# A change to a kernel

A Trainium2 kernel in raw Bass. Each change is traced through the code before it is run; then its result is given, and at the end why.

## The inputs

From the reference program:

~~~python
D_MODEL = 2048
BATCH = 1
SEQ = 256
DEPTH = 2
CHUNK = 64
D_MIX = D_MODEL
N_MIXERS = 4
GROUP_W = D_MIX // N_MIXERS
LRU_HEADS = 4
LRU_BLOCK = GROUP_W // LRU_HEADS
LRU_CONV = 4
LRU_C = 8.0
SCONV_W = 3
GLA_HEADS = 4
GLA_DK = GROUP_W // (2 * GLA_HEADS)
GLA_DV = GROUP_W // GLA_HEADS
GLA_RANK = 16
GLA_TAU = 16.0
ATT_HEADS = 4
ATT_HD = GROUP_W // ATT_HEADS
ATT_PREV_CHUNKS = 8
ATT_BAND = ATT_PREV_CHUNKS + 1
REL_CLIP = 256
N_GROUPS = 4
EXPERTS_PER_GROUP = 4
N_EXPERTS = N_GROUPS * EXPERTS_PER_GROUP
TOP_K = 2
D_EXPERT = D_MODEL // 4
LN_EPS = 1e-5
RMS_EPS = 1e-6
DN_ALPHA = (2 * DEPTH) ** 0.25
DN_BETA = (8 * DEPTH) ** -0.25
IN_SPLITS = (GROUP_W, GROUP_W,
             GROUP_W, GROUP_W, GROUP_W,
             GLA_HEADS * GLA_DK, GLA_HEADS * GLA_DK, GROUP_W, GROUP_W, GLA_RANK,
             GROUP_W, GROUP_W, GROUP_W)
D_IN = sum(IN_SPLITS)
SPLIT_POINTS = tuple(int(p) for p in np.cumsum(IN_SPLITS)[:-1])
~~~

The reference program's inputs, by name, type and shape:

~~~text
x: float32 [1, 256, 2048]
ln0_g: float32 [2048]
ln0_b: float32 [2048]
w_in: float32 [2, 2048, 5648]
conv_a_w: float32 [2, 4, 512]
conv_a_b: float32 [2, 512]
lru_wa: float32 [2, 4, 128, 128]
lru_ba: float32 [2, 512]
lru_wx: float32 [2, 4, 128, 128]
lru_bx: float32 [2, 512]
lru_lam: float32 [2, 512]
conv_b_w: float32 [2, 3, 512]
gla_wa2: float32 [2, 16, 256]
gla_ba2: float32 [2, 256]
gla_norm_w: float32 [2, 512]
att_rel_bias: float32 [2, 4, 513]
w_out: float32 [2, 2048, 2048]
ln1_g: float32 [2, 2048]
ln1_b: float32 [2, 2048]
w_rg: float32 [2, 2048, 4]
b_rg: float32 [2, 4]
w_re: float32 [2, 2048, 16]
b_re: float32 [2, 16]
w_gate: float32 [2, 16, 2048, 512]
w_up: float32 [2, 16, 2048, 512]
w_down: float32 [2, 16, 512, 2048]
ln2_g: float32 [2, 2048]
ln2_b: float32 [2, 2048]
~~~

## The kernel

This version passes the check below. Parts that the changes do not touch are left out, as marked.

~~~python
from contextlib import ExitStack
import numpy as np
import concourse.bass as bass
from concourse import mybir
F32 = mybir.dt.float32
F32R = mybir.dt.float32r
I32 = mybir.dt.int32
U32 = mybir.dt.uint32
ALU = mybir.AluOpType
ACT = mybir.ActivationFunctionType
AX = mybir.AxisListType
P = 128
BLK = 32
KB = 256
BIG = 3.0e38
NEG = -1.0e30
W_IN = [("cqk", 2560), ("ax", 0), ("cv", 3072), ("dq", 4112), ("dk", 4624), ("cg", 3584), ("dv", 5136),
        ("ag", 512), ("bc", 1536), ("bh", 2048), ("bb", 1024)]
TOKEN_MAJOR = ("cv", "dv")
C_A = 4096
RANK = 16
MIX_K = (8, 0, 12, 4)
ROWS = {"conv_a_w": (0, 16), "conv_a_b": (16, 4), "lru_ba": (20, 4), "lru_bx": (24, 4), "lru_lam": (28, 4),
        "conv_b_w": (32, 12), "gla_ba2": (44, 2), "gla_norm_w": (46, 4)}
NROWS = 50
class Signal:
    def __init__(self, sem, per_layer):
        self.sem, self.per_layer = sem, per_layer
    def at(self, layer, k):
        return layer * self.per_layer + k
def trunk(nc, x, ln0_g, ln0_b, w_in, conv_a_w, conv_a_b, lru_wa, lru_ba, lru_wx, lru_bx, lru_lam, conv_b_w,
          gla_wa2, gla_ba2, gla_norm_w, att_rel_bias, w_out, ln1_g, ln1_b, w_rg, b_rg, w_re, b_re,
          w_gate, w_up, w_down, ln2_g, ln2_b, out):
    _, T, D = x.shape
    L, E = w_gate.shape[0], w_gate.shape[1]
    F = w_gate.shape[3]
    KD = D // P
    KF = F // P
    NT = T // P
    CH = 64
    HEADS = 4
    G = w_rg.shape[2]
    NR = G + E
    NB_MAX = 2 * T // BLK + E
    N_IN = len(W_IN)
    N_OUT = D // 512
    NQ = 4 * (N_IN + N_OUT)
    UNITS = 6
    AHEAD = 3
    SLOTS = 9
    PER_E = 6
    FIXED = 2
    assert NQ % UNITS == 0 and T == 256 and D == 2048 and F == 512
    ALPHA = float((2 * L) ** 0.25)
    LN_EPS, RMS_EPS = 1e-5, 1e-6
    LRU_C, TAU = 8.0, 16.0
    ctx = ExitStack()
    with ctx:
        def sb(name, shape, dt=F32):
            return ctx.enter_context(nc.sbuf_tensor(name, shape, dt))
        def semaphore(name):
            return ctx.enter_context(nc.semaphore(name))
        def signal(name, per_layer):
            return Signal(semaphore(name), per_layer)
        h = sb("h", [P, NT, D])
        room_at = (nc.sbuf_base + 31) // 32 * 32
        room = sb("room", [P, 184 * KB])
        ring_at, arena_at = room_at, room_at + 96 * 1024
        SLOT_KIB = (64, 80, 112, 0, 16, 128, 32, 48, 96)
        def part(name, shape, at):
            return nc.alloc_sbuf_tensor_at(name, shape, F32R, offset=at)
        def area(kib, words):
            return room[:, (96 + kib) * KB:(96 + kib) * KB + words]
        def unit(kib):
            return area(kib, 1024)
        def late(kib, words):
            return room[:, (64 + kib) * KB:(64 + kib) * KB + words]
        def blocks(ap, n):
            return ap.rearrange("p (b t) -> p b t", b=n)
# ... lines 80 to 88 left out
        c_qk, a_qT, b_c = unit(48), unit(48), unit(48)
        c_aT, c_wa2 = area(52, T), area(53, 256)
        c_wca = area(54, KD * 32).rearrange("p (k r) -> p k r", k=KD)
        c_sq, b_p = unit(52), unit(52)
        a_PT = blocks(area(52, HEADS * 384), HEADS)
        c_bcum, c_t1 = area(56, 512), area(58, 512)
        c_rs, b_cv = unit(56), unit(56)
        c_qd, c_ki, c_ke = area(60, 512), area(62, 512), area(64, 512)
        r_g, a_H = unit(60), area(62, 1024)
        r_x, a_kT, b_h = unit(66), unit(66), unit(66)
        r_w = area(70, 1024).rearrange("p (m h j) -> p m h j", m=2, h=HEADS)
        r_d = unit(70)
        c_keT = area(74, 512).rearrange("p (t c) -> p t c", t=NT)
        c_scT = blocks(unit(76), 8)
        a_P = blocks(area(74, HEADS * 384), HEADS)
        c_v, c_g = unit(80), unit(80)
        c_state = area(84, 3 * 256).rearrange("p (n b v) -> p n b v", n=3, b=2)
        a_v = unit(84)
        mix_at = {8: (80, 84), 0: (70, 74), 12: (0, 4), 4: (8, 12)}
        mix_hi = {k: part(f"mix_hi_{k}", [P, 4, T], arena_at + a * 1024) for k, (a, _) in mix_at.items()}
        mix_lo = {k: part(f"mix_lo_{k}", [P, 4, T], arena_at + b * 1024) for k, (_, b) in mix_at.items()}
        gb = area(48, 2 * D).rearrange("p (m n) -> p m n", m=2)
        wr = area(64, KD * 32).rearrange("p (k n) -> p k n", k=KD)
        hT_r = area(66, KD * T).rearrange("p (k t) -> p k t", k=KD)
        lgp = area(82, T)
        h_k = area(66, NT * D).rearrange("p (t k q) -> p t k q", t=NT, k=KD)
        xrow, xe, yraw = area(64, 512), area(85, 512), area(48, 512)
        place, place_2 = area(50, T), area(51, T)
        rows = area(52, 4 * T).rearrange("p (r t) -> p r t", r=4)
        wide = area(74, D)
        hmid, sgate, hmT = area(56, P), area(56, 2 * P)[:, P:2 * P], area(57, P)
        hot = area(87, NT * BLK).rearrange("p (t s) -> p t s", t=NT)
        block_iota = area(87, 3 * BLK)[:, 2 * BLK:3 * BLK]
        slot_col = area(87, 3 * BLK + 1)[:, 3 * BLK:3 * BLK + 1]
        par_rows = area(60, P)
        ident, ones, before, anti = sb("ident", [P, P]), sb("ones", [P, P]), sb("before", [P, P]), sb("anti", [P, P])
        causal = sb("causal", [P, P])
        lo_row, hi_row = sb("lo_row", [1, P]), sb("hi_row", [1, P])
        par = sb("par", [P, L, NROWS])
        cs, csn = sb("cs", [P, L, 4]), sb("csn", [P, L, 4])
        sp = sb("sp", [P, 4, L * 4])
        lnc = sb("lnc", [P, 1 + 2 * L, 2, KD])
        fold = sb("fold", [P, 32])
        desc = sb("desc", [P, 4])
        iota = sb("iota", [P, BLK])
        limits = sb("limits", [P, T // BLK - 1])
        slot_of = sb("slot_of", [P, 1])
        stats = sb("stats", [P, NT, 4, 6])
        mv = sb("mv", [P, NT, 2])
        rstd = sb("rstd", [P, NT, 2])
        sums, shift, eps_col = sb("sums", [P, 5]), sb("shift", [P, 2]), sb("eps_col", [P, 1])
        nmax, rsum = sb("nmax", [P, 2, HEADS]), sb("rsum", [P, 2, HEADS])
        blast = sb("blast", [P, 8])
        br = sb("br", [P, NR])
        def small(at, shape):
            n = int(np.prod(shape))
            ap = area(83, 512)[:, at:at + n]
            if len(shape) == 2:
                return ap.rearrange("p (a b) -> p a b", b=shape[1])
            return ap.rearrange("p (a b c) -> p a b c", b=shape[1], c=shape[2])
# ... lines 149 to 153 left out
        gval, wts = small(288, (NT, 1)), small(290, (2, NT, 1))
        M = small(294, (3, NT, 16))
        pos, pos12 = small(390, (NT, 16)), small(422, (2, NT, 1))
        tab = small(426, (3, 16))
        total = small(474, (1, 1))
        key, expert_at, tabf = small(0, (1, 16))[:, 0, :], small(16, (1, 16))[:, 0, :], small(80, (3, 16))
        sorted_by = lgp.rearrange("p (e n) -> p e n", e=16)
        table_by = xe.rearrange("p (r e n) -> p r e n", r=2, e=16)
        t32 = sb("t32", [P, 2, NT, 16])
        hot_2 = sb("hot_2", [P, 2, NT, BLK])
        over = sb("over", [P, 16, T // BLK - 1])
        carry = sb("carry", [P, 1])
        tabi = sb("tabi", [P, 5, 16], I32)
        first_key = sb("first_key", [P, 16])
        ps = ctx.enter_context(nc.psum_tensor("ps", [P, 8, 512], F32))
        def banks(b, n):
            return ps[:, b:b + n, :].rearrange("p b n -> p (b n)")
        def w_raw(i):
            return room[:, i * 2048:i * 2048 + 2048].rearrange("p (k n) -> p k n", k=4)
        def slot_words(u):
            at = SLOT_KIB[u % SLOTS] * KB
            return room[:, at:at + 4096]
        def unit_gu(u):
            return slot_words(u).rearrange("p (m k n) -> p m k n", m=2, k=4)
        def unit_down(u):
            return slot_words(u).rearrange("p (f n) -> p f n", f=2)
        w_loaded = [semaphore(f"w_loaded_{i}") for i in range(UNITS)]
        w_rounded, w_split, w_used = (signal(n, NQ) for n in ("w_rounded", "w_split", "w_used"))
        unit_loaded = [semaphore(f"unit_loaded_{s}") for s in range(SLOTS)]
        x_loaded = [[semaphore(f"x_loaded_{t}{i}") for i in range(2)] for t in range(NT)]
        par_loaded, lnc_loaded, lnc0_loaded = semaphore("par_loaded"), semaphore("lnc_loaded"), semaphore("lnc0_loaded")
        small_loaded, bias_loaded = signal("small_loaded", 16 * 5), signal("bias_loaded", 16)
        pads_ready = semaphore("pads_ready")
        router_loaded = signal("router_loaded", 16 * 4)
        lru_loaded = signal("lru_loaded", 16 * 2)
        gb_in_loaded = semaphore("gb_in_loaded")
        gb1_loaded = signal("gb1_loaded", 32)
        stored = semaphore("stored")
        consts = semaphore("consts")
        par_T, par_ready = semaphore("par_T"), semaphore("par_ready")
        sp_in, sp_exp, cs_ready = semaphore("sp_in"), semaphore("sp_exp"), semaphore("cs_ready")
        eps_ready, std0_ready, shift_ready = semaphore("eps_ready"), signal("std0_ready", 1), signal("shift_ready", 1)
        var_ready, std_ready = semaphore("var_ready"), semaphore("std_ready")
        xn_ready = [semaphore(f"xn_ready_{t}") for t in range(NT)]
        xnT_done, hT_act, hT_dve = (semaphore(n) for n in ("xnT_done", "hT_act", "hT_dve"))
        h_ready = semaphore("h_ready")
        hT_rounded, hT_split = signal("hT_rounded", 4), signal("hT_split", 4)
        z_evac = signal("z_evac", 2 * (N_IN - 1))
        out_first, res_add = signal("out_first", 1), signal("res_add", 2 * N_OUT)
        att_scores, att_max, att_exp, att_prob = (signal(n, 1) for n in ("att_scores", "att_max", "att_exp", "att_prob"))
        att_pT, att_pTs, att_o, att_done = (signal(n, 1) for n in ("att_pT", "att_pTs", "att_o", "att_done"))
        ca_done, ca_evac, la_done, la_abs, la_ln, bc_ready = (
            signal(n, 1) for n in ("ca_done", "ca_evac", "la_done", "la_abs", "la_ln", "bc_ready"))
        exps_ready, qk_ready, sc_zero = (signal(n, 1) for n in ("exps_ready", "qk_ready", "sc_zero"))
        ke_T, ke_evac, gsc_done, gsc_evac = (signal(n, 1) for n in ("ke_T", "ke_evac", "gsc_done", "gsc_evac"))
        kv_done, state_ready, go_done, sq_ready, ms_done, ms_sqrt, rs_done, gla_done = (
            signal(n, 1) for n in ("kv_done", "state_ready", "go_done", "sq_ready", "ms_done", "ms_sqrt", "rs_done",
                                   "gla_done"))
        u_ready, gates_done, gates_free, at_ready, om_ready, mult_ready, lru_done = (
            signal(n, 1) for n in ("u_ready", "gates_done", "gates_free", "at_ready", "om_ready", "mult_ready",
                                   "lru_done"))
        mixb_ready = signal("mixb_ready", 2)
        mix_rounded, mix_split = signal("mix_rounded", 4), signal("mix_split", 4)
        lgp_done, lgp_ready = signal("lgp_done", 1), signal("lgp_ready", 1)
        fold_ready = semaphore("fold_ready")
        logits_done, ex_in, ex_ready, m_ready, ranks_done, tab_ready = (
            signal(n, 1) for n in ("logits_done", "ex_in", "ex_ready", "m_ready", "ranks_done", "tab_ready"))
        affine_done, hk_ready = signal("affine_done", 1), signal("hk_ready", NT)
        spread_done, spread_ready, wts_ready = (signal(n, 1) for n in ("spread_done", "spread_ready", "wts_ready"))
        first_hot, first_gathered, first_rows, first_turned = (
            signal(n, 1) for n in ("first_hot", "first_gathered", "first_rows", "first_turned"))
        hot_ready, xrow_done, xrow_ready, xT_done, xe_ready, gu_done, sg_ready, hm_ready, hmT_done, hmT_ready = (
            semaphore(n) for n in ("hot_ready", "xrow_done", "xrow_ready", "xT_done", "xe_ready", "gu_done",
                                   "sg_ready", "hm_ready", "hmT_done", "hmT_ready"))
        y_done, y_ready, place_ready, sc_done, added = (
            semaphore(n) for n in ("y_done", "y_ready", "place_ready", "sc_done", "added"))
        gu_half, y_half = semaphore("gu_half"), semaphore("y_half")
        block = ctx.enter_context(nc.Block())
        def expert_row(eng, row, e):
            lo, hi = {0: (1, T // BLK), 1: (0, 4096), 2: (0, E - 1), 3: (1, 4096), 4: (1, NB_MAX)}[row]
            return eng.value_load(tabi[0:1, row, bass.ds(e, 1)], min_val=lo, max_val=hi)
        def bank_order(head):
            return (head % 2) * 2 + head // 2
        def load_parameters(eng, l):
            for name, ap in (("conv_a_w", conv_a_w), ("conv_b_w", conv_b_w)):
                r0, n = ROWS[name]
                eng.dma_start(par_rows[l * NROWS + r0:l * NROWS + r0 + n, :],
                              ap[l].rearrange("k (b c) -> (k b) c", c=P)).then_inc(par_loaded, 16)
            for name, ap in (("conv_a_b", conv_a_b), ("lru_ba", lru_ba), ("lru_bx", lru_bx), ("lru_lam", lru_lam),
                             ("gla_ba2", gla_ba2), ("gla_norm_w", gla_norm_w)):
                r0, n = ROWS[name]
                eng.dma_start(par_rows[l * NROWS + r0:l * NROWS + r0 + n, :],
                              ap[l].rearrange("(b c) -> b c", c=P)).then_inc(par_loaded, 16)
        @block.sync
        def _(eng):
            def load_quarter(l, n):
                s, q = n // 4, n % 4
                if s < N_IN:
                    c0 = W_IN[s][1]
                    src = w_in[l, :, c0:c0 + 512].rearrange("(p k) n -> p k n", k=KD)[:, 4 * q:4 * q + 4, :]
                else:
                    c0, k0 = (s - N_IN) * 512, MIX_K[q]
                    src = w_out[l, :, c0:c0 + 512].rearrange("(k p) n -> p k n", p=P)[:, k0:k0 + 4, :]
                if n >= UNITS:
                    eng.wait_ge(w_used.sem, w_used.at(l, n - UNITS + 1))
                eng.dma_start(w_raw(n % UNITS), src).then_inc(w_loaded[n % UNITS], 16)
            def load_entry(l):
                if l:
                    last_block = expert_row(eng, 3, E - 1)
                    eng.wait_ge(gu_done, last_block)
                for n in range(2):
# ... lines 265 to 282 left out
            def load_vectors(g, b):
                for m, v in enumerate((g, b)):
                    eng.dma_start(gb_in[:, m, :], v.rearrange("(o n) -> o n", o=1).to_broadcast([P, D])
                                  ).then_inc(gb_in_loaded, 16)
# ... lines 287 to 291 left out
            for l in range(L):
# ... lines 293 to 311 left out
                for m, v in enumerate((ln1_g, ln1_b)):
                    eng.dma_start(gb[:, m, :], v[l:l + 1].to_broadcast([P, D])).then_inc(gb1_loaded.sem, 16)
                def weights(w, e):
                    if e < FIXED:
                        return w[l, e]
                    return w.rearrange("l e a b -> (l e) a b")[bass.ds(l * E + number, 1)].rearrange("o a b -> (o a) b")
                for u in range(PER_E * E):
                    e, i = u // PER_E, u % PER_E
                    if e >= FIXED and i == 0:
                        number = expert_row(eng, 2, e)
                    if u >= SLOTS:
                        if u == SLOTS:
                            eng.wait_ge(tab_ready.sem, tab_ready.at(l, 1))
                        if u == SLOTS or (u - SLOTS) % PER_E == 0:
                            last_block = expert_row(eng, 3, (u - SLOTS) // PER_E)
# ... lines 327 to 346 left out
                else:
                    eng.wait_ge(y_done, expert_row(eng, 3, E - 1))
                    load_vectors(ln2_g[l], ln2_b[l])
            for t in range(NT):
# ... lines 351 to 353 left out
        def var_count(n, t):
            return NT * n + t + 1 - n // 2
# ... lines 356 to 386 left out
            def affine(vectors):
                for t in range(NT):
                    eng.tensor_tensor(h[:, t, :], h[:, t, :], vectors[:, 0, :], ALU.mult)
                eng.drain()
                for t in range(NT):
                    eng.tensor_tensor(h[:, t, :], h[:, t, :], vectors[:, 1, :], ALU.add).then_inc(h_ready, 1)
# ... lines 393 to 399 left out
        def _(eng):
            def round_w(l, n):
                if n >= 4:
                    eng.wait_ge(w_used.sem, w_used.at(l, n - 3))
                eng.wait_ge(w_loaded[n % UNITS], 16 * (l * (NQ // UNITS) + n // UNITS + 1))
                eng.activation(w_hi[n % 4][:], w_raw(n % UNITS), ACT.Copy).then_inc(w_rounded.sem, 1)
            def root(n, t):
                eng.wait_ge(var_ready, var_count(n, t))
                eng.activation(rstd[:, t, 0:1], rstd[:, t, 1:2], ACT.Sqrt).then_inc(std_ready, 1)
            def transposed(n, c, dst):
                eng.wait_ge(xnT_done, n * 8 + c + 1)
                for k in (2 * c, 2 * c + 1):
                    last = eng.activation(dst[:, k, :], ps[:, c, (k % 2) * T:(k % 2) * T + T], ACT.Identity,
                                          bias=lnc[:, n, 1, k:k + 1], scale=lnc[:, n, 0, k:k + 1])
                last.then_inc(hT_act, 1)
            def entry(l):
                def rounded(q):
                    eng.wait_ge(hT_dve, 8 * l + q + 1)
                    eng.activation(hT_hi[:, 4 * q:4 * q + 4, :], hT[:, 4 * q:4 * q + 4, :], ACT.Copy
                                   ).then_inc(hT_rounded.sem, 1)
                transposed(2 * l, 0, hT)
                transposed(2 * l, 2, hT)
                eng.drain()
                rounded(0)
                transposed(2 * l, 4, hT)
                if l == 0:
                    round_w(0, 1)
                eng.drain()
                rounded(1)
                transposed(2 * l, 6, hT)
                round_w(l, 2)
                eng.drain()
                rounded(2)
                rounded(3)
# ... lines 434 to 445 left out
            for l in range(L):
                def rounds(first, end):
                    for n in range(first, end):
                        round_w(l, n)
                def evacuate(s, dst, func=ACT.Copy, scale=1.0):
                    b = 2 * (s % 2)
                    eng.wait_ge(w_used.sem, w_used.at(l, 4 * s + 4))
                    for i in range(2):
                        eng.activation(dst[:, i * 512:i * 512 + 512], ps[:, b + i, :], func, scale=scale
                                       ).then_inc(z_evac.sem, 1)
# ... lines 456 to 539 left out
                def round_mix(k):
                    eng.activation(mix_hi[k][:], mixT[:, k:k + 4, :], ACT.Copy).then_inc(mix_rounded.sem, 1)
# ... lines 542 to 554 left out
                for t in range(NT):
                    root(2 * l + 1, t)
                if l == 0:
                    eng.wait_ge(lnc_loaded, 16 * 4 * L)
                for c in range(0, 8, 2):
                    transposed(2 * l + 1, c, hT_r)
                eng.wait_ge(lgp_done.sem, lgp_done.at(l, 1))
                eng.activation(lgp, ps[:, 0, 0:T], ACT.Copy).then_inc(lgp_ready.sem, 1)
                for t in range(NT):
                    eng.activation(h_k[:, t], h[:, t, :].rearrange("a (p k) -> a k p", k=KD), ACT.Copy
                                   ).then_inc(hk_ready.sem, 1)
                eng.wait_ge(ex_in.sem, ex_in.at(l, 1))
                eng.activation(ex, ex, ACT.Exp).then_inc(ex_ready.sem, 1)
                def copy_of(done, count, dst, b, ready):
                    eng.wait_ge(done, count)
                    eng.activation(dst, ps[:, b, 0:dst.shape[1]], ACT.Copy).then_inc(ready, 1)
                copy_of(first_gathered.sem, first_gathered.at(l, 1), xrow, 3, first_rows.sem)
                eng.wait_ge(affine_done.sem, affine_done.at(l, 1))
                eng.wait_ge(spread_done.sem, spread_done.at(l, 1))
                eng.activation(rows.rearrange("p r t -> p (r t)"), banks(4, 2), ACT.Copy).then_inc(spread_ready.sem, 1)
                eng.wait_ge(tab_ready.sem, tab_ready.at(l, 1))
                g0, nb = expert_row(eng, 1, 0), expert_row(eng, 4, 0)
                with eng.Fori(0, nb) as j:
                    g = g0 + j
                    eng.wait_ge(gu_done, g + 1)
                    eng.activation(sgate, ps[:, 0, 0:P], ACT.Silu).then_inc(sg_ready, 1)
                    copy_of(xrow_done, g + 1, xrow, 3, xrow_ready)
                    copy_of(hmT_done, g + 1, hmT, 1, hmT_ready)
                    copy_of(y_done, g + 1, yraw, 2, y_ready)
                if l + 1 < L:
                    for n in range(2):
                        round_w(l + 1, n)
                eng.activation(sums[:, 4:5], eps_col[:], ACT.Sqrt)
                for c in range(4):
                    eng.wait_ge(added, (g0 + nb + l) * 8 + c + 17)
                    eng.activation(wide[:, c * 512:c * 512 + 512], h[:, 0, c * 512:c * 512 + 512], ACT.Copy, accum_out=sums[:, c:c + 1])
                eng.drain()
                eng.activation(xrow[:, 0:4], sums[:, 0:4], ACT.Copy, scale=-1.0 / D, accum_out=shift[:, 0:1])
                eng.drain()
                eng.activation(wide, h[:, 0, :], ACT.Square, bias=shift[:, 0:1], accum_out=sums[:, 4:5])
                eng.drain()
                eng.activation(rstd[:, 0, 0:1], sums[:, 4:5], ACT.Sqrt, bias=eps_col[:], scale=1.0 / D
                               ).then_inc(std0_ready.sem, 1)
                eng.wait_ge(shift_ready.sem, shift_ready.at(l, 1))
                eng.activation(h[:, 0, :], h[:, 0, :], ACT.Identity, bias=shift[:, 1:2], scale=rstd[:, 0, 1:2]
                               ).then_inc(xn_ready[0], 1)
                root(2 * l + 2, 1)
                if l + 1 < L:
                    entry(l + 1)
        @block.tensor
        def _(eng):
            def turn(n, early):
                def part(c, t):
                    for k in (2 * c, 2 * c + 1):
                        o = (k % 2) * T + t * P
                        last = eng.transpose(ps[:, c, o:o + P], h[:, t, k:D:KD], ident[:])
                    return last
                eng.wait_ge(xn_ready[0], n + 1)
                for c in early:
# ... lines 614 to 621 left out
            for l in range(L):
                def project(s, first, end):
# ... lines 624 to 626 left out
                    for q in range(first, end):
# ... lines 628 to 631 left out
                        for o in range(2 if name in TOKEN_MAJOR else 4):
                            for k in range(4):
                                kk = 4 * q + k
                                hi, lo = w_hi[n % 4][:, k, :], w_lo[n % UNITS][:, k, :]
                                for j, (x_, w_) in enumerate(((hT_hi, hi), (hT_hi, lo), (hT_lo, hi))):
                                    opens, ends = kk == 0 and j == 0, kk == KD - 1 and j == 2
                                    if name in TOKEN_MAJOR:
# ... lines 639 to 755 left out
                for c in range(N_OUT):
# ... lines 757 to 762 left out
                    def half(q, t):
                        n, k0 = 4 * s + q, MIX_K[q]
                        if t == 0:
                            eng.wait_ge(w_split.sem, w_split.at(l, n + 1))
                        for k in range(4):
                            hi, lo = w_hi[n % 4][:, k, :], w_lo[n % UNITS][:, k, :]
                            for j, (m, w) in enumerate(((mix_hi[k0], hi), (mix_hi[k0], lo), (mix_lo[k0], hi))):
                                last = eng.matmul(ps[:, b + t, :], m[:, k, t * P:t * P + P], w,
                                                  start=(q == 0 and k == 0 and j == 0), stop=(q == 3 and k == 3 and j == 2))
                        return last
# ... lines 773 to 805 left out
                eng.matmul(ps[:, 1, 32:48], ones[:], M[:, 2, 1, :], start=False, stop=True).then_inc(ranks_done.sem, 1)
                def gather(ready, count, done):
                    eng.wait_ge(ready, count)
                    for t in range(NT):
                        for c in range(4):
                            r0 = BLK * c
                            last = eng.matmul(ps[r0:r0 + BLK, 3, :], hot[:, t, :],
                                              h_k[:, t, 4 * c:4 * c + 4, :],
                                              start=(t == 0), stop=(t == NT - 1), tile_position=(0, r0))
                    last.then_inc(done, 1)
                def turn_rows(ready, count, done):
                    eng.wait_ge(ready, count)
                    for q in range(4):
                        last = eng.transpose(ps[:, 3, q * P:q * P + P], xrow[:, q * P:q * P + P], ident[:])
                    last.then_inc(done, 1)
                def scatter(g, t):
                    if t == 0:
                        eng.wait_ge(place_ready, g + l + 1)
                        eng.wait_ge(y_ready, g + 1)
                    for c in range(4):
                        r0 = BLK * c
                        eng.wait_ge(added, (g + l) * 8 + 4 * t + c + 13)
                        eng.matmul(ps[:, 4 + c, :], place[r0:r0 + BLK, t * P:t * P + P], yraw[r0:r0 + BLK, :],
                                   start=True, stop=True, tile_position=(r0, 0)).then_inc(sc_done, 1)
                def expert_block(g, first_unit, period):
                    def loaded(u):
                        per_layer = len(range(u % SLOTS, PER_E * E, SLOTS))
                        eng.wait_ge(unit_loaded[u % SLOTS], period * 64 + 32 * (per_layer * l + u // SLOTS + 1))
                    eng.wait_ge(xe_ready, g + l + 1)
                    for i in range(4):
                        u = first_unit + i
                        loaded(u)
                        for k in range(4):
                            x0 = (4 * k + i) * BLK
                            for c in range(4):
                                r0 = BLK * c
                                last = eng.matmul(ps[r0:r0 + BLK, 0, 0:2 * P], xe[:, x0:x0 + BLK],
                                                  unit_gu(u)[:, :, k, c * P:c * P + P],
                                                  start=(i == 0 and k == 0), stop=(i == 3 and k == 3), tile_position=(0, r0))
                        if i == 1:
                            last.then_inc(gu_half, 1)
                    last.then_inc(gu_done, 1)
                    gather(hot_ready, g + l + 1, xrow_done)
                    scatter(g, 0)
                    eng.wait_ge(hm_ready, g + 1)
                    eng.transpose(ps[:, 1, 0:P], hmid, ident[:]).then_inc(hmT_done, 1)
                    turn_rows(xrow_ready, g + 1, xT_done)
                    eng.wait_ge(hmT_ready, g + 1)
                    for f in range(KF):
                        u = first_unit + 4 + f // 2
                        if f % 2 == 0:
                            loaded(u)
                        for c in range(4):
                            r0 = BLK * c
                            last = eng.matmul(ps[r0:r0 + BLK, 2, :], hmT[:, BLK * f:BLK * f + BLK],
                                              unit_down(u)[:, f % 2, c * 512:c * 512 + 512],
                                              start=(f == 0), stop=(f == KF - 1), tile_position=(0, r0))
# ... lines 863 to 865 left out
                    last.then_inc(y_done, 1)
                eng.wait_ge(hk_ready.sem, hk_ready.at(l, NT))
                gather(first_hot.sem, first_hot.at(l, 1), first_gathered.sem)
                turn_rows(first_rows.sem, first_rows.at(l, 1), first_turned.sem)
                eng.wait_ge(wts_ready.sem, wts_ready.at(l, 1))
                for i in range(2):
# ... lines 872 to 875 left out
                last.then_inc(spread_done.sem, 1)
                eng.wait_ge(tab_ready.sem, tab_ready.at(l, 1))
                g0, nb = expert_row(eng, 1, 0), expert_row(eng, 4, 0)
                def expert(e, first_unit, period):
                    n, g1 = expert_row(eng, 0, e), expert_row(eng, 1, e)
                    with eng.Fori(0, n) as j:
                        expert_block(g1 + j, first_unit, period)
                with eng.Fori(0, E // 3) as period:
                    for i in range(3):
                        expert(period * 3 + i, PER_E * i, period)
                expert(E - 1, PER_E * (E - 1), 0)
                for t in range(NT):
                    scatter(g0 + nb, t)
                if l + 1 < L:
                    turn(2 * l + 2, range(4))
        @block.vector
        def _(eng):
            def tt(o, a, b, op):
                return eng.tensor_tensor(o, a, b, op)
            def ts(o, a, s1, s2, op0, op1=None):
                return eng.tensor_scalar(o, a, s1, s2, op0, op1) if op1 is not None else eng.tensor_scalar(o, a, s1, None, op0)
            def split_w(l, n):
                eng.wait_ge(w_rounded.sem, w_rounded.at(l, n + 1))
                tt(w_lo[n % UNITS][:], w_raw(n % UNITS), w_hi[n % 4][:].bitcast(F32), ALU.subtract
                   ).then_inc(w_split.sem, 1)
            def variance(t, eps):
                eng.drain()
                eng.bn_aggr(mv[:, t, :], stats[:, t, :, :].rearrange("p c s -> p (c s)"))
                eng.drain()
                ts(rstd[:, t, 1:2], mv[:, t, 1:2], eps, None, ALU.add).then_inc(var_ready, 1)
            def normalize(n, t):
                eng.wait_ge(std_ready, var_count(n, t))
                eng.reciprocal(rstd[:, t, 1:2], rstd[:, t, 0:1])
                eng.drain()
                ts(h[:, t, :], h[:, t, :], mv[:, t, 0:1], rstd[:, t, 1:2], ALU.subtract, ALU.mult).then_inc(xn_ready[t], 1)
            def transposed(n, c, dst):
                eng.wait_ge(xnT_done, n * 8 + c + 1)
                for k in (2 * c, 2 * c + 1):
                    last = ts(dst[:, k, :], ps[:, c, (k % 2) * T:(k % 2) * T + T], lnc[:, n, 0, k:k + 1],
                              lnc[:, n, 1, k:k + 1], ALU.mult, ALU.add)
                last.then_inc(hT_dve, 1)
            def entry(l):
                def rest(q):
                    eng.wait_ge(hT_rounded.sem, hT_rounded.at(l, q + 1))
                    tt(hT_lo[:, 4 * q:4 * q + 4, :], hT[:, 4 * q:4 * q + 4, :], hT_hi[:, 4 * q:4 * q + 4, :].bitcast(F32),
                       ALU.subtract).then_inc(hT_split.sem, 1)
                transposed(2 * l, 1, hT)
                transposed(2 * l, 3, hT)
                if l == 0:
                    split_w(0, 0)
                eng.drain()
                rest(0)
                transposed(2 * l, 5, hT)
                eng.drain()
                rest(1)
                split_w(l, 1)
                transposed(2 * l, 7, hT)
                eng.drain()
                rest(2)
                split_w(l, 2)
                rest(3)
            def pads():
                eng.memset(c_wa2, 0.0)
                eng.memset(c_wca[:, :, RANK:32], 0.0).then_inc(pads_ready, 1)
# ... lines 940 to 982 left out
            for l in range(L):
                def splits(first, end):
                    for n in range(first, end):
                        split_w(l, n)
                def column(name, i):
                    return par[:, l, ROWS[name][0] + i:ROWS[name][0] + i + 1]
# ... lines 989 to 1014 left out
                tt(c_t1.rearrange("p (n c) -> p n c", c=CH), bc3[:, :, CH - 1:CH].to_broadcast([P, 8, CH]), bc3,
                   ALU.subtract).then_inc(bc_ready.sem, 1)
                splits(10, 11)
                eng.wait_ge(exps_ready.sem, exps_ready.at(l, 1))
# ... lines 1019 to 1028 left out
                def tap(d):
                    for b in range(4):
                        last = eng.scalar_tensor_tensor(u[:, b, d:T], xin[:, b, 0:T - d],
                                                        column("conv_a_w", (3 - d) * 4 + b), u[:, b, d:T],
                                                        ALU.mult, ALU.add)
                    return last
# ... lines 1035 to 1113 left out
                def rest_mix(n, k):
                    eng.wait_ge(mix_rounded.sem, mix_rounded.at(l, n))
                    tt(mix_lo[k][:], mixT[:, k:k + 4, :], mix_hi[k][:].bitcast(F32), ALU.subtract
                       ).then_inc(mix_split.sem, 1)
# ... lines 1118 to 1144 left out
                def residual(c, t):
                    sl = h[:, t, c * 512:c * 512 + 512]
                    eng.scalar_tensor_tensor(sl, sl, ALPHA, ps[:, 2 * ((N_IN + c) % 2) + t, :], ALU.mult, ALU.add
                                             ).then_inc(res_add.sem, 1)
                    eng.drain()
                    eng.bn_stats(stats[:, t, c, :], sl)
# ... lines 1151 to 1174 left out
                def first_of(dst, rank, vals, top):
                    rows_of = [P, NT, 5, 4]
                    eng.tensor_reduce(top, vals, AX.X, ALU.max)
                    eng.drain()
                    tt(rank, vals, top.to_broadcast(rows_of), ALU.is_equal)
                    eng.drain()
                    tt(rank, rank, desc[:].rearrange("p (o u n) -> p o u n", o=1, u=1).to_broadcast(rows_of), ALU.mult)
                    eng.drain()
                    eng.tensor_reduce(rkm, rank, AX.X, ALU.max)
                    eng.drain()
                    tt(dst, rank, rkm.to_broadcast(rows_of), ALU.is_equal)
                    eng.drain()
# ... lines 1187 to 1195 left out
                tt(M[:, 2], M[:, 0], M[:, 1], ALU.add).then_inc(m_ready.sem, 1)
                tt(ex[:, :, 0:4], lg[:, :, 0, :], top_1[:, :, 0, :].to_broadcast([P, NT, 4]), ALU.subtract)
                tt(gap.rearrange("p t (g o) -> p t g o", o=1), top_2[:, :, 1:5, :], top_1[:, :, 1:5, :], ALU.subtract)
                eng.drain()
                tt(gap, gap, oh_1[:, :, 0, :], ALU.mult)
                eng.drain()
                eng.tensor_reduce(ex[:, :, 4:5], gap, AX.X, ALU.add).then_inc(ex_in.sem, 1)
                eng.wait_ge(ranks_done.sem, ranks_done.at(l, 1))
                tt(over[:], ps[:, 1, 32:48].rearrange("p (e o) -> p e o", o=1).to_broadcast([P, 16, T // BLK - 1]),
                   limits[:].rearrange("p (o n) -> p o n", o=1).to_broadcast([P, 16, T // BLK - 1]), ALU.is_gt)
                eng.drain()
                eng.tensor_reduce(tab[:, 0, :], over[:], AX.X, ALU.add)
# ... lines 1208 to 1217 left out
                eng.drain()
                eng.scalar_tensor_tensor(pos, tab[:, 1:2, :].to_broadcast([P, NT, 16]), float(BLK),
                                         ps[:, 1, 0:NT * 16].rearrange("p (t e) -> p t e", t=NT), ALU.mult, ALU.add)
                eng.tensor_copy(block_iota, iota[:])
# ... lines 1222 to 1225 left out
                eng.drain()
                def mark(ready):
                    tt(hot_2[:], block_iota.rearrange("p (o u s) -> p o u s", o=1, u=1).to_broadcast([P, 2, NT, BLK]),
                       pos12.to_broadcast([P, 2, NT, BLK]), ALU.is_equal)
                    eng.drain()
                    tt(hot, hot_2[:, 0], hot_2[:, 1], ALU.add).then_inc(ready, 1)
                    ts(block_iota, block_iota, float(BLK), None, ALU.add)
                    eng.drain()
                mark(first_hot.sem)
                eng.tensor_reduce(expert_at, sorted_by, AX.X, ALU.add)
                ts(tab[:, 1, :], tab[:, 1, :], carry[:], None, ALU.add)
                eng.tensor_copy(tab[:, 2, :], iota[:, 0:16])
                eng.tensor_reduce(total[:, 0, :], tab[:, 0, :], AX.X, ALU.add)
                eng.drain()
                tt(sorted_by, expert_at.rearrange("p (o n) -> p o n", o=1).to_broadcast([P, 16, 16]),
                   iota[:, 0:16].rearrange("p (e o) -> p e o", o=1).to_broadcast([P, 16, 16]), ALU.is_equal)
                eng.drain()
                for r0, r1 in ((0, 2), (2, 3)):
                    n = r1 - r0
                    tt(table_by[:, 0:n], tab[:, r0:r1].rearrange("p r (o e) -> p r o e", o=1).to_broadcast([P, n, 16, 16]),
                       sorted_by.rearrange("p (o n) e -> p o n e", o=1).to_broadcast([P, n, 16, 16]), ALU.mult)
                    eng.drain()
                    eng.tensor_reduce(tabf[:, r0:r1], table_by[:, 0:n], AX.X, ALU.add)
                    eng.drain()
                eng.tensor_copy(tabi[:, 0:3, :], tabf)
                eng.tensor_copy(tabi[:, 4, 0:1], total[:, 0, :])
                tt(carry[:], carry[:], total[:, 0, :], ALU.add)
                tt(tabi[:, 3, :], tabf[:, 0, :], tabf[:, 1, :], ALU.add).then_inc(tab_ready.sem, 1)
                eng.wait_ge(ex_ready.sem, ex_ready.at(l, 1))
                eng.tensor_reduce(gval, ex[:, :, 0:4], AX.X, ALU.add)
                ts(wts[:, 1], ex[:, :, 4:5], 1.0, None, ALU.add)
                eng.drain()
                eng.scalar_tensor_tensor(gval, gval, ALPHA, wts[:, 1], ALU.mult, ALU.mult)
                eng.drain()
                eng.reciprocal(wts[:, 0], gval)
                eng.drain()
                tt(wts[:, 1], wts[:, 0], ex[:, :, 4:5], ALU.mult).then_inc(wts_ready.sem, 1)
                def take_rows(done, count):
                    g_, b_ = (lnc[:, 2 * l + 1, i, :].rearrange("p (c q o) -> p q c o", q=4, o=1).to_broadcast([P, 4, 4, BLK])
                              for i in range(2))
                    x4 = xe.rearrange("p (q c s) -> p q c s", q=4, c=4)
                    eng.wait_ge(done, count)
                    tt(x4, ps[:, 3, :].rearrange("p (q c s) -> p q c s", q=4, c=4), g_, ALU.mult)
                    eng.drain()
                    tt(x4, x4, b_, ALU.add).then_inc(xe_ready, 1)
                def add_block(g, t):
                    for c in range(4):
                        eng.wait_ge(sc_done, (g + l) * 8 + 4 * t + c + 1)
                        sl = h[:, t, c * 512:c * 512 + 512]
                        tt(sl, sl, ps[:, 4 + c, :], ALU.add).then_inc(added, 1)
                eng.wait_ge(gb1_loaded.sem, gb1_loaded.at(l, 32))
                eng.wait_ge(hk_ready.sem, hk_ready.at(l, NT))
                tt(h[:, 0, :], h[:, 0, :], gb[:, 0, :], ALU.mult)
                take_rows(first_turned.sem, first_turned.at(l, 1))
                tt(h[:, 1, :], h[:, 1, :], gb[:, 0, :], ALU.mult)
                tt(h[:, 0, :], h[:, 0, :], gb[:, 1, :], ALU.add)
                eng.drain()
                tt(h[:, 1, :], h[:, 1, :], gb[:, 1, :], ALU.add).then_inc(affine_done.sem, 1)
                eng.wait_ge(first_gathered.sem, first_gathered.at(l, 1))
                mark(hot_ready)
                eng.wait_ge(spread_ready.sem, spread_ready.at(l, 1))
                eng.memset(place, 0.0).then_inc(place_ready, 1)
                eng.tensor_copy(slot_col, slot_of[:])
                eng.drain()
                eng.wait_ge(tab_ready.sem, tab_ready.at(l, 1))
                g0, nb = expert_row(eng, 1, 0), expert_row(eng, 4, 0)
                with eng.Fori(0, nb) as j:
                    g = g0 + j
                    eng.wait_ge(sg_ready, g + 1)
                    tt(hmid, sgate, ps[:, 0, P:2 * P], ALU.mult).then_inc(hm_ready, 1)
                    add_block(g, 0)
                    take_rows(xT_done, g + 1)
                    add_block(g, 1)
                    eng.scalar_tensor_tensor(place, rows[:, 0, :], slot_col, rows[:, 2, :], ALU.is_equal, ALU.mult)
                    eng.scalar_tensor_tensor(place_2, rows[:, 1, :], slot_col, rows[:, 3, :], ALU.is_equal, ALU.mult)
                    eng.drain()
                    tt(place, place, place_2, ALU.add).then_inc(place_ready, 1)
                    ts(slot_col, slot_col, float(BLK), None, ALU.add)
                    mark(hot_ready)
                for t in range(NT):
                    add_block(g0 + nb, t)
                eng.drain()
                for c in range(N_OUT):
                    eng.bn_stats(stats[:, 1, c, :], h[:, 1, c * 512:c * 512 + 512])
                variance(1, LN_EPS / ALPHA ** 2)
                eng.wait_ge(std0_ready.sem, std0_ready.at(l, 1))
                eng.reciprocal(rstd[:, 0, 1:2], rstd[:, 0, 0:1])
                eng.drain()
                tt(shift[:, 1:2], shift[:, 0:1], rstd[:, 0, 1:2], ALU.mult).then_inc(shift_ready.sem, 1)
                normalize(2 * l + 2, 1)
                if l + 1 < L:
                    eng.drain()
# ... lines 1318 to 1327 left out
_INS = ['x', 'ln0_g', 'ln0_b', 'w_in', 'conv_a_w', 'conv_a_b', 'lru_wa', 'lru_ba', 'lru_wx', 'lru_bx', 'lru_lam',
        'conv_b_w', 'gla_wa2', 'gla_ba2', 'gla_norm_w', 'att_rel_bias', 'w_out', 'ln1_g', 'ln1_b', 'w_rg', 'b_rg',
        'w_re', 'b_re', 'w_gate', 'w_up', 'w_down', 'ln2_g', 'ln2_b']
def kernel(**inputs):
    import numpy as _np
    import concourse.bacc as _bacc
    from concourse import mybir as _mybir
    from concourse.bass_utils import run_bass_kernel_spmd as _run
    nc = _bacc.Bacc("TRN2", target_bir_lowering=False, num_devices=1)
    arrays, args = {}, []
    for name in _INS:
        a = _np.ascontiguousarray(inputs[name])
        arrays[f"in_{name}_dram"] = a
        args.append(nc.dram_tensor(f"in_{name}_dram", a.shape, _mybir.dt.from_np(a.dtype), kind="ExternalInput").ap())
    args.append(nc.dram_tensor("out_0_dram", inputs["x"].shape, _mybir.dt.float32, kind="ExternalOutput").ap())
# ... lines 1343 to 1346 left out
~~~

## The check

Each version is built for the chip and then run in the instruction-level simulator with its race detector on. The run must end, and the outputs must be finite and agree with the reference within bounds. A version can fail by a data race, a semaphore race, a deadlock, NaN or inf, wrong values, a read of memory that it has not written, or a refusal by the build. The simulator fills memory that was never written with NaN and refuses most reads of bytes that still belong to an earlier tile. The race detector takes semaphore waits and drains, with what follows from them, as order. Queue order serves between TensorE's matmuls and transposes, except in the row-tile case below; on another engine it does not order a compute instruction's write after an earlier compute instruction's read, whatever the distance. It also counts as data races, when nothing orders them, two engines on one PSUM bank and 32-partition quadrant, reads included; two matmuls from different row tiles of one tiling mode into one bank and quadrant; and two Pool instructions in which different Q7 cores both read or both write the same 16 partitions, the cores being counted from each operand's start partition. A wait on an engine's compute instruction covers its earlier compute instructions. Most reads of SBUF or PSUM bytes last written under another tensor's name are refused, padding included.

## Change 1, to the kernel above

~~~diff
--- before.py
+++ after.py
@@ -116,7 +116,7 @@
         place, place_2 = area(50, T), area(51, T)
         rows = area(52, 4 * T).rearrange("p (r t) -> p r t", r=4)
         wide = area(74, D)
-        hmid, sgate, hmT = area(56, P), area(56, 2 * P)[:, P:2 * P], area(57, P)
+        hmid, sgate, hmT = area(82, P), area(82, 2 * P)[:, P:2 * P], area(87, 2 * P)[:, P:2 * P]
         hot = area(87, NT * BLK).rearrange("p (t s) -> p t s", t=NT)
         block_iota = area(87, 3 * BLK)[:, 2 * BLK:3 * BLK]
         slot_col = area(87, 3 * BLK + 1)[:, 3 * BLK:3 * BLK + 1]
@@ -163,7 +163,7 @@
         hot_2 = sb("hot_2", [P, 2, NT, BLK])
         over = sb("over", [P, 16, T // BLK - 1])
         carry = sb("carry", [P, 1])
-        tabi = sb("tabi", [P, 5, 16], I32)
+        tabi = sb("tabi", [P, 6, 16], I32)
         first_key = sb("first_key", [P, 16])
         ps = ctx.enter_context(nc.psum_tensor("ps", [P, 8, 512], F32))
         def banks(b, n):
@@ -218,7 +218,7 @@
         fold_ready = semaphore("fold_ready")
         logits_done, ex_in, ex_ready, m_ready, ranks_done, tab_ready = (
             signal(n, 1) for n in ("logits_done", "ex_in", "ex_ready", "m_ready", "ranks_done", "tab_ready"))
-        affine_done, hk_ready = signal("affine_done", 1), signal("hk_ready", NT)
+        gain_done, hk_ready = signal("gain_done", 1), signal("hk_ready", NT)
         spread_done, spread_ready, wts_ready = (signal(n, 1) for n in ("spread_done", "spread_ready", "wts_ready"))
         first_hot, first_gathered, first_rows, first_turned = (
             signal(n, 1) for n in ("first_hot", "first_gathered", "first_rows", "first_turned"))
@@ -230,7 +230,7 @@
         gu_half, y_half = semaphore("gu_half"), semaphore("y_half")
         block = ctx.enter_context(nc.Block())
         def expert_row(eng, row, e):
-            lo, hi = {0: (1, T // BLK), 1: (0, 4096), 2: (0, E - 1), 3: (1, 4096), 4: (1, NB_MAX)}[row]
+            lo, hi = {0: (1, T // BLK), 1: (0, 4096), 2: (0, E - 1), 3: (1, 4096), 4: (E, NB_MAX), 5: (E - 1, 4096)}[row]
             return eng.value_load(tabi[0:1, row, bass.ds(e, 1)], min_val=lo, max_val=hi)
         def bank_order(head):
             return (head % 2) * 2 + head // 2
@@ -569,7 +569,7 @@
                     eng.wait_ge(done, count)
                     eng.activation(dst, ps[:, b, 0:dst.shape[1]], ACT.Copy).then_inc(ready, 1)
                 copy_of(first_gathered.sem, first_gathered.at(l, 1), xrow, 3, first_rows.sem)
-                eng.wait_ge(affine_done.sem, affine_done.at(l, 1))
+                eng.wait_ge(gain_done.sem, gain_done.at(l, 1))
                 eng.wait_ge(spread_done.sem, spread_done.at(l, 1))
                 eng.activation(rows.rearrange("p r t -> p (r t)"), banks(4, 2), ACT.Copy).then_inc(spread_ready.sem, 1)
                 eng.wait_ge(tab_ready.sem, tab_ready.at(l, 1))
@@ -595,10 +595,10 @@
                 eng.drain()
                 eng.activation(rstd[:, 0, 0:1], sums[:, 4:5], ACT.Sqrt, bias=eps_col[:], scale=1.0 / D
                                ).then_inc(std0_ready.sem, 1)
+                root(2 * l + 2, 1)
                 eng.wait_ge(shift_ready.sem, shift_ready.at(l, 1))
                 eng.activation(h[:, 0, :], h[:, 0, :], ACT.Identity, bias=shift[:, 1:2], scale=rstd[:, 0, 1:2]
                                ).then_inc(xn_ready[0], 1)
-                root(2 * l + 2, 1)
                 if l + 1 < L:
                     entry(l + 1)
         @block.tensor
@@ -831,7 +831,7 @@
                     def loaded(u):
                         per_layer = len(range(u % SLOTS, PER_E * E, SLOTS))
                         eng.wait_ge(unit_loaded[u % SLOTS], period * 64 + 32 * (per_layer * l + u // SLOTS + 1))
-                    eng.wait_ge(xe_ready, g + l + 1)
+                    eng.wait_ge(xe_ready, g + 1)
                     for i in range(4):
                         u = first_unit + i
                         loaded(u)
@@ -845,7 +845,7 @@
                         if i == 1:
                             last.then_inc(gu_half, 1)
                     last.then_inc(gu_done, 1)
-                    gather(hot_ready, g + l + 1, xrow_done)
+                    gather(hot_ready, g + 1, xrow_done)
                     scatter(g, 0)
                     eng.wait_ge(hm_ready, g + 1)
                     eng.transpose(ps[:, 1, 0:P], hmid, ident[:]).then_inc(hmT_done, 1)
@@ -1249,6 +1249,8 @@
                     eng.drain()
                 eng.tensor_copy(tabi[:, 0:3, :], tabf)
                 eng.tensor_copy(tabi[:, 4, 0:1], total[:, 0, :])
+                eng.scalar_tensor_tensor(tabi[:, 5, 0:1], total[:, 0, :], 1.0, carry[:], ALU.subtract, ALU.add)
+                eng.drain()
                 tt(carry[:], carry[:], total[:, 0, :], ALU.add)
                 tt(tabi[:, 3, :], tabf[:, 0, :], tabf[:, 1, :], ALU.add).then_inc(tab_ready.sem, 1)
                 eng.wait_ge(ex_ready.sem, ex_ready.at(l, 1))
@@ -1273,35 +1275,44 @@
                         eng.wait_ge(sc_done, (g + l) * 8 + 4 * t + c + 1)
                         sl = h[:, t, c * 512:c * 512 + 512]
                         tt(sl, sl, ps[:, 4 + c, :], ALU.add).then_inc(added, 1)
+                def hidden(g):
+                    eng.wait_ge(sg_ready, g + 1)
+                    tt(hmid, sgate, ps[:, 0, P:2 * P], ALU.mult).then_inc(hm_ready, 1)
+                def place_rows():
+                    eng.scalar_tensor_tensor(place, rows[:, 0, :], slot_col, rows[:, 2, :], ALU.is_equal, ALU.mult)
+                    eng.scalar_tensor_tensor(place_2, rows[:, 1, :], slot_col, rows[:, 3, :], ALU.is_equal, ALU.mult)
+                    eng.drain()
+                    tt(place, place, place_2, ALU.add).then_inc(place_ready, 1)
+                    ts(slot_col, slot_col, float(BLK), None, ALU.add)
+                take_rows(first_turned.sem, first_turned.at(l, 1))
+                eng.wait_ge(first_gathered.sem, first_gathered.at(l, 1))
+                mark(hot_ready)
                 eng.wait_ge(gb1_loaded.sem, gb1_loaded.at(l, 32))
                 eng.wait_ge(hk_ready.sem, hk_ready.at(l, NT))
                 tt(h[:, 0, :], h[:, 0, :], gb[:, 0, :], ALU.mult)
-                take_rows(first_turned.sem, first_turned.at(l, 1))
-                tt(h[:, 1, :], h[:, 1, :], gb[:, 0, :], ALU.mult)
+                tt(h[:, 1, :], h[:, 1, :], gb[:, 0, :], ALU.mult).then_inc(gain_done.sem, 1)
+                eng.tensor_copy(slot_col, slot_of[:])
+                eng.drain()
                 tt(h[:, 0, :], h[:, 0, :], gb[:, 1, :], ALU.add)
-                eng.drain()
-                tt(h[:, 1, :], h[:, 1, :], gb[:, 1, :], ALU.add).then_inc(affine_done.sem, 1)
-                eng.wait_ge(first_gathered.sem, first_gathered.at(l, 1))
-                mark(hot_ready)
                 eng.wait_ge(spread_ready.sem, spread_ready.at(l, 1))
                 eng.memset(place, 0.0).then_inc(place_ready, 1)
-                eng.tensor_copy(slot_col, slot_of[:])
-                eng.drain()
                 eng.wait_ge(tab_ready.sem, tab_ready.at(l, 1))
                 g0, nb = expert_row(eng, 1, 0), expert_row(eng, 4, 0)
-                with eng.Fori(0, nb) as j:
+                hidden(g0)
+                tt(h[:, 1, :], h[:, 1, :], gb[:, 1, :], ALU.add)
+                eng.drain()
+                with eng.Fori(0, nb - 1) as j:
                     g = g0 + j
-                    eng.wait_ge(sg_ready, g + 1)
-                    tt(hmid, sgate, ps[:, 0, P:2 * P], ALU.mult).then_inc(hm_ready, 1)
                     add_block(g, 0)
                     take_rows(xT_done, g + 1)
                     add_block(g, 1)
-                    eng.scalar_tensor_tensor(place, rows[:, 0, :], slot_col, rows[:, 2, :], ALU.is_equal, ALU.mult)
-                    eng.scalar_tensor_tensor(place_2, rows[:, 1, :], slot_col, rows[:, 3, :], ALU.is_equal, ALU.mult)
-                    eng.drain()
-                    tt(place, place, place_2, ALU.add).then_inc(place_ready, 1)
-                    ts(slot_col, slot_col, float(BLK), None, ALU.add)
+                    place_rows()
                     mark(hot_ready)
+                    hidden(g + 1)
+                last = expert_row(eng, 5, 0)
+                add_block(last, 0)
+                add_block(last, 1)
+                place_rows()
                 for t in range(NT):
                     add_block(g0 + nb, t)
                 eng.drain()
~~~

### Trace

1. The diff, hunk by hunk.
 - `hmid`, `sgate` go from arena KiB 56 to 82 (words 0..127, 128..255). `hmT` goes from 57 to 87, words 128..255.
 - `tabi` grows from 5 to 6 rows of 16 int32.
 - `affine_done` becomes `gain_done`, one increment a layer, awaited by ScalarE before it writes `rows`.
 - `expert_row`: row 4 has low bound E, and new row 5 is bounded (E-1, 4096).
 - ScalarE: `root(2 * l + 2, 1)` moves before the `shift_ready` wait.
 - TensorE: waits on `xe_ready` and `hot_ready` fall from g+l+1 to g+1.
 - VectorE: `tabi[:, 5, 0:1]` is written, with a drain before `carry` is updated.
 - VectorE: first `take_rows` and `mark(hot_ready)` precede the gb products; the loop is peeled to nb-1 trips with `hidden` rotated; a tail does the last block.

2. Does 82 collide? `h_k` is `area(66, NT * D)`, 4096 words, so 66..82. `wide` is 74..82. `small` starts at 83. Only `lgp`/`sorted_by` (82..83) shares the bytes. `sorted_by` is last read in the `table_by` products, each followed by a drain, before the `tab_ready` increment. ScalarE writes `sgate` after waiting for `tab_ready`; VectorE writes `hmid` after those drains. In layer 1 `lgp` is rewritten behind `lgp_done`, far after the last transpose of `hmid`. Both views are of `room`, written before being read, so the name rule is met. Closed.

3. Does 87 collide? `hot` has words 0..63, `block_iota` 64..95, `slot_col` 96, `hmT` 128..255; `xe` is 85..87. The area ends at 88, and room is 184 KiB = 96 + 88. `a_v` and `mix_lo_8` use these bytes in the mixer phase; TensorE reads `mix_lo_8` before the logits, and the first `hmT` write follows `hmT_done` in the block loop. Closed.

4. Space. h 16384 + room 188416 = 204800 bytes. Small tensors: five squares 2560, two rows 1024, par 416, cs/csn 64, sp 128, lnc 640, fold 128, desc 32, iota 128, limits 32, slot_of 32, stats 192, mv 32, rstd 32, sums/shift/eps 96, nmax/rsum 64, blast 32, br 96, t32 256, hot_2 512, over 448, carry 32, tabi 384, first_key 64: 7424 in all. Total 212224, against 208 KiB = 212992, the figure the Trainium skill gives in its SBUF page as approximately usable. It leaves 768 bytes, less alignment of the base. The growth is 64 bytes. It fits unless an unseen line allocates more.

5. Row 5. (total - 1.0) + carry is g0 + nb - 1, since `tab[:, 1]` had the old `carry` added. Is `carry` still old? The update comes after the new drain, so write-after-read is ordered too. `total` was reduced, then drained. All operands are [P, 1] in SBUF; the output converts to int32 as the neighbours do. Each expert has at least one block (row 0 bound 1), so nb >= 16: row 4 low bound 16 and row 5 low bound 15 hold. VectorE reads row 5 after its own `tab_ready` wait.

6. Counts for `xe_ready` and `hot_ready`. Each layer now gives 1 + (nb-1) = nb of each. Take nb = 20 in layer 0. Block 0 waits 1: initial. Block 10 waits 11: initial plus ten trips. Block 19 waits 20: initial plus nineteen. Layer 1, g0 = 20: block 20 waits 21, the initial one of layer 1. The old `+ l` paid for the extra increment, now gone. The last block still gathers and turns rows for a block that does not exist; `hot` was marked for it in the last trip. Its `xT_done` increment makes 20 per layer, which agrees with g+1 later. Correct.

7. `place_ready`: memset 1, loop nb-1, tail 1 = nb+1, which matches g+l+1 and the final `scatter(g0 + nb, t)`. `added`: nb blocks plus the final, 8 each, unchanged, so ScalarE's `(g0 + nb + l) * 8 + c + 17` still fits. `hm_ready`: `hidden(g0)` plus nb-1 = nb.

8. Can rotated `hidden(g + 1)` deadlock? It waits `sg_ready` g+2, hence `gu_done` g+2, hence TensorE through block g and `xe_ready` g+2, which `take_rows` gave in the same trip. TensorE's block g needs `added` from both add_blocks, also earlier in the trip. Lines 863 to 865 are left out; presumably the `scatter(g, 1)` call is there, and its `added` waits are met by `add_block(g, 0)`. ScalarE reaches the Silu after its `y_done` g+1 wait, which needs nothing later from VectorE. First trip: `hidden(g0)` needs ScalarE past `gain_done`, `spread_done` and `tab_ready`. `gain_done` is earlier on VectorE; `spread_done` needs `wts_ready`, earlier too. The gu matmuls need `xe_ready` g0+1, earlier. No cycle.

9. gb is 48..64: gain 48..56, bias 56..64. Who overwrites the gain half? `rows` (52..56) by ScalarE after `gain_done`, set on the second product, which covers the first. `place` (50) by VectorE memset: queue order does not order this write after the gain reads, but the drain after the `slot_col` copy does. `yraw` by ScalarE comes later. Who overwrites the bias half while `h[:, 1]` is being biased during block g0? ScalarE writes 82, 64..66, 87 and 48..50 only. That is why `hmid` left 56. Closed.

10. h hazards. Both products precede a drain, then the h0 bias; the h1 bias follows that drain as well. Another drain stands before `add_block(g, 0)`. The products wait for `hk_ready`, so ScalarE's copies have read h.

11. First `take_rows` before `mark`: `xe` shares bytes with `table_by`, whose reduce was drained. Bank 3 is read after `first_turned`; TensorE's next bank 3 write waits `hot_ready` g0+1, issued after that read. `hot` is rewritten after `first_gathered`. In the loop, `xT_done` g+1 covers gather g before `mark`, and bank 3 is rewritten only after `hot_ready` g+2.

12. Reuse of `sgate`, `hmid` and bank 0: gu of g+1 waits for `xe_ready` g+2, after `hidden(g)`. Then Silu g+1 follows. `hmid` for g+1 is written after `sg_ready` g+2, behind ScalarE's `y_done` wait and so behind the transpose of g. Bank 0 is read by VectorE only after ScalarE's Silu completes.

13. Tail: the loop's last `mark` drains, so `slot_col` and `place` are settled for the last `place_rows`. `place` is rewritten after the `sc_done` of both halves of the last block, and `place_rows` drains between its products and its sum. With the last `take_rows` removed, the wait on the last `xT_done` goes. Later overwrites of `xe`, `hot` and `xrow` lie behind `y_done` or next-layer TensorE signals; ScalarE's `wide` over `h_k` and its `xrow` write follow its own `y_done` wait. `turn` rewrites bank 3 on TensorE itself, after a read by ScalarE that `xrow_ready` closed.

14. `root` earlier: `var_ready` comes from `variance(1, ...)`, before VectorE waits `std0_ready`, and needs nothing from ScalarE beyond earlier work. It writes `rstd[:, 1, 0:1]`, read by `normalize` after `std_ready`. No cycle.

15. No fault was found. The riskiest new access is the bias read of gb 56..64 during block g0, closed by moving `hmid` and `hmT`; next is the memset of `place` over the gain, closed by the drain. Residual doubt is in the left-out lines and the tight space total. The forecast is a pass.

Verdict before the run: it passes the check (chance of passing: 86 in 100).

### Result

The version passed the check. It also gave the right result on a Trainium2 chip.

## Why change 1 passed

A near version failed with a data race:

~~~text
PsumBankConflict: PSUM bank conflict (core 0): PE WRITE(ps) and the earlier Activation READ(ps) both use PSUM bank 4, partitions 0-31, and nothing orders them: the earlier instruction is Activation instruction #164 and engine PE is only synchronized with Activation instructions through #163.
Prior Instruction I-2683 : ACT Activation wait:S[spread_done]>=1 out=[dt.float32@room_set+37888:[[47104, 128], [1, 1024]]] in=[dt.float32@ps_set+2048:[[4096, 128], [1, 1024]], 0, 1, 0] func=ActivationFunctionType.Copy  update:S[spread_ready]++1
[cut]
~~~

From that version to this one:

~~~diff
--- before.py
+++ after.py
@@ -1292,13 +1292,13 @@
                 tt(h[:, 0, :], h[:, 0, :], gb[:, 0, :], ALU.mult)
                 tt(h[:, 1, :], h[:, 1, :], gb[:, 0, :], ALU.mult).then_inc(gain_done.sem, 1)
-                eng.drain()
+                eng.tensor_copy(slot_col, slot_of[:])
+                eng.drain()
+                tt(h[:, 0, :], h[:, 0, :], gb[:, 1, :], ALU.add)
+                eng.wait_ge(spread_ready.sem, spread_ready.at(l, 1))
                 eng.memset(place, 0.0).then_inc(place_ready, 1)
-                eng.tensor_copy(slot_col, slot_of[:])
-                tt(h[:, 0, :], h[:, 0, :], gb[:, 1, :], ALU.add)
                 eng.wait_ge(tab_ready.sem, tab_ready.at(l, 1))
                 g0, nb = expert_row(eng, 1, 0), expert_row(eng, 4, 0)
                 hidden(g0)
                 tt(h[:, 1, :], h[:, 1, :], gb[:, 1, :], ALU.add)
-                eng.wait_ge(spread_ready.sem, spread_ready.at(l, 1))
                 eng.drain()
                 with eng.Fori(0, nb - 1) as j:
~~~

The tightest place is PSUM bank 4. ScalarE copies `banks(4, 2)` into `rows` and then increments `spread_ready`. TensorE's first `scatter(g, 0)` writes `ps[:, 4 + c, :]` after waiting for `place_ready`, `y_ready` and `added`. It has no wait of its own on `spread_ready`, so the order has to come through VectorE.

In this version `eng.wait_ge(spread_ready.sem, ...)` stands before `eng.memset(place, 0.0).then_inc(place_ready, 1)`. A matmul behind `place_ready` is therefore behind the copy.

The near version put the memset first and the wait after `hidden(g0)` and the h1 bias add. The message names the result: PE WRITE on bank 4 against the Activation READ, instruction #164, with PE synchronized only through #163. The printed instruction waits for `spread_done`, writes room word offset 37888, which is (96 + 52) * 256, the start of `rows`, and updates `spread_ready`.

The message gives the rule that decides this: two engines on one bank and partitions 0-31 need an order. The Trainium skill's PSUM page gives the same rule per bank and quadrant, with a hardware error on a real overlap. The kernel before the change also had the wait ahead of the memset.

The trace in hindsight. The forecast was right. Step 9 looked at this memset, but only against the gain reads; no step tested banks 4 and 5 through `spread_ready`, so the main risk stayed open.
Step 2, "Only `lgp`/`sorted_by` (82..83) shares the bytes": `c_v`, `c_g` and `mix_hi` of key 8 also cover 80..84.
Step 8, "block g needs `added` from both add_blocks, also earlier in the trip": the highest `scatter(g, 1)` wait is 8(g+l)+20, and base 16, implied by ScalarE's +17, plus 8(g+l)+4 after `add_block(g, 0)` meets it.
Step 8 guessed the call in lines 863 to 865. The run settles step 4's doubt over space and the step 8 deadlock question.

To carry over. When a semaphore wait moves past an instruction whose increment another engine awaits, check what that increment was passing on, including PSUM reads by a third engine in the bank the waiter writes next.
